# A change to a kernel

A Trainium2 kernel in Tile. Each change is traced through the code before it is run; then its result is given, and at the end why.

## The inputs

From the reference program:

~~~python
D_MODEL = 1024
BATCH = 1
SEQ = 512
DEPTH = 2
RW_HEADS = 8
RW_HEAD_DIM = 64
RW_WIDTH = RW_HEADS * RW_HEAD_DIM
RW_DECAY_RANK = 64
RW_ICLR_RANK = 64
RW_GATE_RANK = 128
RW_COLS = 3 * RW_WIDTH + RW_DECAY_RANK + RW_ICLR_RANK + RW_GATE_RANK
RW_GN_EPS = 64e-5
RET_HEADS = 4
RET_QK_DIM = 64
RET_V_DIM = 128
RET_QK_WIDTH = RET_HEADS * RET_QK_DIM
RET_V_WIDTH = RET_HEADS * RET_V_DIM
RET_COLS = 2 * RET_QK_WIDTH + 2 * RET_V_WIDTH
RET_CHUNK = 128
ROPE_BASE = 10000.0
SG_GROUPS = 4
SG_CHUNK = 128
SG_WIDTH = 512
SG_GROUP_DIM = SG_WIDTH // SG_GROUPS
SG_COLS = 2 * SG_WIDTH
N_BRANCH = 3
BRANCH_WIDTH = 512
GATE_COLS = N_BRANCH * D_MODEL
IN_COLS = RW_COLS + RET_COLS + SG_COLS + GATE_COLS
D_FF = 2816
CONV_WIDTH = 3
EPS = 1e-6
kernel_name = "hybrid_rwkv7_retention_sgu_gated_merge"
~~~

The reference program's inputs, by name, type and shape:

~~~text
x: float32 [1, 512, 1024]
norm1_g: float32 [2, 1024]
w_in: float32 [2, 1024, 7424]
rw_mu: float32 [2, 1792]
rw_w0: float32 [2, 512]
rw_w_up: float32 [2, 64, 512]
rw_a0: float32 [2, 512]
rw_a_up: float32 [2, 64, 512]
rw_g_up: float32 [2, 128, 512]
rw_k_k: float32 [2, 512]
rw_k_a: float32 [2, 512]
rw_r_k: float32 [2, 8, 64]
rw_lnx_g: float32 [2, 8, 64]
rw_lnx_b: float32 [2, 8, 64]
sg_ln_g: float32 [2, 512]
sg_ln_b: float32 [2, 512]
sg_w_s: float32 [2, 4, 128, 128]
sg_b: float32 [2, 4, 128]
w_branch: float32 [2, 3, 512, 1024]
w_out: float32 [2, 1024, 1024]
norm2_g: float32 [2, 1024]
ffn_w_up: float32 [2, 1024, 5632]
ffn_conv_w: float32 [2, 3, 5632]
ffn_conv_b: float32 [2, 5632]
ffn_w_down: float32 [2, 2816, 1024]
final_g: float32 [1024]
~~~

## The kernel

This version passes the check below. Parts that the changes do not touch are left out, as marked.

~~~python
import math
from contextlib import ExitStack, nullcontext, suppress
import numpy as np
import concourse.bass as bass
from concourse import mybir
F32 = mybir.dt.float32
F32R = mybir.dt.float32r
AF = mybir.ActivationFunctionType
ALU = mybir.AluOpType
AX = mybir.AxisListType
ADD, SUB, MUL, POW, MAX = ALU.add, ALU.subtract, ALU.mult, ALU.pow, ALU.max
L = 2
D = 1024
S = 512
NC = 4
NFF = 22
DFF = 2816
RWC, RETC, SGC = 1792, 1536, 1024
NU, NR, NFP = 31, 16, 39
FIRST = (12, 4, 0, 8)
FILL = (36, 2, 1)
KEPT = 6
PRE = {(0, "f", 2): 0, (0, "f", 4): 1, (0, "f", 6): 2, (0, "f", 8): 3, (0, "d", 0): 4, (0, "d", 1): 5, (0, "d", 2): 6, (0, "d", 3): 7,
       (0, "d", 4): 8, (0, "d", 5): 9, (0, "d", 6): 10}
SEQ = "0 H 0 S 0 U S U S 0 S 0 0 S 2 2 Y 0 0 2 1 2 1 2 1 2 1 2 1 2 1 1 1"
NRAW = 3
AHEAD = {None: 2, "p": 4, "r": 3, "f": 3, "u": 5, "q": 4}
DEEP = 6
EXP_HALF = math.exp(-0.5)
PC = {}
# ... lines 31 to 35 left out
NPC = _o
CC = {}
# ... lines 38 to 41 left out
NCC = _o
class Emit:
    def __init__(self, ctx, tc, a, plan=None):
# ... lines 45 to 48 left out
        tp = lambda n, b, **k: ctx.enter_context(tc.tile_pool(name=n, bufs=b, **k))
# ... lines 50 to 58 left out
    def nm(self, s):
        self.cnt += 1
        return f"{s}_{self.cnt}"
    def u(self, shape=(128, 512), dt=F32, n="u"):
        return self.up.tile(list(shape), dt, name=self.nm(n), tag="u")
    def acc(self, shape=(128, 512)):
        return self.pa.tile(list(shape), F32, name=self.nm("acc"), tag="acc")
    def sm(self, shape=(128, 512)):
        return self.ps.tile(list(shape), F32, name=self.nm("sm"), tag="sm")
    def small(self, shape, n="s", bufs=None):
        kw = {} if bufs is None else {"bufs": bufs}
        return self.sp.tile(list(shape), F32, name=self.nm(n), tag=n, **kw)
    def rw(self, shape, n, bufs):
        return self.rwp.tile(list(shape), F32, name=self.nm(n), tag=n, bufs=bufs)
    def r(self, shape=(128, 512), dt=F32, n="r"):
        return self.rg.tile(list(shape), dt, name=self.nm(n), tag="r")
    def unit(self, name, l, i, c0, n=512):
        at = len(self.used)
        self.used.append((name, l, i, c0, n, self.pool))
        if self.plan is None:
            self.load(self.used[at])
            self.part(self.used[at])
            return self.parts.pop()
        assert self.plan[at] == self.used[at]
        done = 0
        while self.npart < len(self.plan):
            u = self.plan[self.npart]
            if u[5] == "p" and done > 1 and self.npart > at:
                break
            done += 1
            if self.npart > at and (self.npart - at > AHEAD[u[5]] or u[5] == "f" and self.fp is None):
                break
            while self.nraw < len(self.plan) and self.nraw < self.npart + (DEEP if self.plan[self.nraw][5] in ("q", "u") else NRAW):
                self.load(self.plan[self.nraw])
            self.part(u)
        return self.parts.pop(0)
    def kept(self, i):
        if self.keep:
            self.tc.keep_in_program_order(i)
    def load(self, u, queue=None):
        name, l, i, c0, n, _ = u
        raw = self.u(n="wr") if u[5] in ("q", "u") and self.nraw % 2 else self.wp.tile([128, 512], F32, name=self.nm("wr"), tag="wr", bufs=NRAW)
        src = self.tsum[i] if name == "tsum" else self.a[name][l, i]
        with self.tc.high_priority():
            self.kept((queue or self.nc.sync).dma_start(raw[:, :n], src[:, c0:c0 + n]))
        self.raws.append(raw)
        self.nraw += 1
    def part(self, u):
        raw, n, pool = self.raws.pop(0), u[4], u[5]
        self.turn = (self.turn + 1) % 5 if pool in ("p", "q") else 4
        if pool is None or self.turn < 3:
            hi, lo = [self.wp.tile([128, 512], F32R, name=self.nm(t), tag=t, bufs=3) for t in ("wh", "wl")]
        else:
            hi, lo = [{"f": self.f, "r": self.r, "u": self.u, "p": self.u, "q": self.u}[pool](dt=F32R, n=t) for t in ("sh", "sl")]
        with self.tc.high_priority() if pool in (None, "p", "q") else nullcontext():
            self.kept(self.nc.scalar.copy(hi[:, :n], raw[:, :n]))
            self.kept(self.nc.vector.tensor_tensor(lo[:, :n], raw[:, :n], hi[:, :n], op=SUB))
        self.parts.append((hi, lo))
        self.npart += 1
    def split(self, src, al=None):
        al = al or self.u
        hi, lo = al(dt=F32R, n="hi"), al(dt=F32R, n="lo")
        self.nc.scalar.copy(hi, src)
        self.nc.vector.tensor_tensor(lo, src, hi, op=SUB)
        return hi, lo
    def mm3(self, ps, w, x, start, stop, **kw):
        (wh, wl), (xh, xl) = w, x
        def mm(*x, **y):
            i = self.nc.tensor.matmul(*x, **y, **kw)
            if self.pin:
                self.tc.keep_in_program_order(i)
        mm(ps, wh, xl, start=start, stop=False)
        mm(ps, wh, xh, start=False, stop=False)
        mm(ps, wl, xh, start=False, stop=stop)
    def matF(self, ps, w, xs):
        for _ in self.matFg(ps, w, xs):
            pass
    def matFg(self, ps, w, xs):
        K = len(xs)
        for k0 in range(0, K, 4):
            nk = min(4, K - k0)
            hi, lo = self.unit(*w[:3], w[3] + k0 * 128, nk * 128)
            for j in range(nk):
                k = k0 + j
                sl = slice(j * 128, j * 128 + 128)
                self.mm3(ps, (hi[:, sl], lo[:, sl]), xs[k], k == 0, k == K - 1)
            yield
    def colF(self, l, idx):
        ps = self.acc()
        self.matF(ps, ("wall", l, idx, 0), self.h)
        return ps
    def supK(self, l, idx):
        pss = [self.acc() for _ in range(NC)]
        for k in range(8):
            w = self.unit("wall", l, idx + k // 2, k % 2 * 512)
            xh, xl = self.h[k]
            for c in range(NC):
                cs = slice(c * 128, c * 128 + 128)
                self.mm3(pss[c], (xh[:, cs], xl[:, cs]), w, k == 0, k == 7)
            if k < 7:
                yield
        return pss
    def supT(self, l, idx):
        w = []
        for cs in ((0, 1), (2, 3)):
            pss = [self.acc() for _ in cs]
            for k in range(8):
# ... lines 166 to 168 left out
                for ps, c in zip(pss, cs):
                    self.mm3(ps, (xh[:, c * 128:c * 128 + 128], xl[:, c * 128:c * 128 + 128]), w[k], k == 0, k == 7)
                if cs[0] and k in (2, 5):
                    yield None, None
            for c in cs:
                yield c, pss[c % 2]
    def norm_z(self, st, xj, gname):
        g = self.p(gname, len(st["z"]))
        hi, lo = self.u(dt=F32R, n="hi"), self.u(dt=F32R, n="lo")
        if self.keep and not st["z"]:
            self.kept(self.nc.vector.tensor_scalar(hi, xj, g, None, op0=MUL))
        else:
            self.kept(self.nc.scalar.activation(hi, xj, AF.Copy, scale=g))
        self.kept(self.nc.vector.scalar_tensor_tensor(lo, xj, g, hi, op0=MUL, op1=SUB))
        st["z"].append((hi, lo))
    def norm_sq(self, st, xj):
        sq = self.u(n="sq")
        self.kept(self.nc.scalar.activation(sq, xj, AF.Square))
        if st["acc"] is not None:
            self.kept(self.nc.vector.tensor_tensor(sq, st["acc"], sq, op=ADD))
        st["acc"] = sq
    def turned(self, o, T, t, q):
        self.nc.vector.transpose(T.rearrange("p (f j d) -> p j f d", j=4, d=32), t.rearrange("p (j f d) -> p j f d", j=4, d=32))
        d = self.trip(T, q)
        for f in range(4):
            q.dma_start(o[32 * f:32 * f + 32, :].rearrange("d (a x) -> d a x", a=4), d[:, f * 128:f * 128 + 128].rearrange("(a d) x -> d a x", d=32))
    def trip(self, t, q):
        d = self.dp.tile([128, 512], F32, name=self.nm("tr"))
        q.dma_start(d, t)
        return d
    def presum(self, l, stage, m):
        if self.pre:
            q, b = self.pre.pop()
            V = self.nc.vector
# ... lines 203 to 206 left out
            for p, t in zip((7, 5, 6, 4), (b[3], b[1], b[0], b[2])):
                self.tsum[q, p] = self.dp.tile([128, 512], F32, name=self.nm("ts"))
                self.nc.gpsimd.dma_start(self.tsum[q, p], t)
        q = PRE.get((l, stage, m))
        if q is not None:
            b = self.fpre.pop(0) if stage == "f" else [self.u(n="pre") for _ in range(4)]
            for i, t in enumerate(b):
                self.nc.gpsimd.dma_start(t, self.a["wdt"][0, 2 * q + i // 2][:, i % 2 * 512:i % 2 * 512 + 512])
            self.pre.append((q, b))
    def norm_new(self):
        return {"z": [], "acc": None}
    def norm_stats(self, st):
        nc = self.nc
        pt = self.sm((128, 4))
        for c in range(NC):
            self.tc.keep_in_program_order(nc.tensor.matmul(pt[:, c:c + 1], st["acc"][:, c * 128:c * 128 + 128], self.c("ones")[:, 0:1], start=True, stop=True))
        ms = self.small((128, 4), "ms")
        nc.vector.tensor_scalar(ms, pt, 1.0 / D, 1e-6, op0=MUL, op1=ADD)
        self.rsT = self.small((128, 4), "rs")
        nc.gpsimd.tensor_tensor(self.rsT, ms, self.c("mhalf")[:, 0:4], op=POW)
    def norm_rows(self):
        pb = self.sm()
        for c in range(NC):
            self.tc.keep_in_program_order(self.nc.tensor.transpose(pb[:, c * 128:c * 128 + 128], self.rsT[:, c:c + 1].to_broadcast([128, 128]), self.c("ident")))
        self.rsF = self.small((128, 512), "rsF", bufs=1)
        self.nc.scalar.copy(self.rsF, pb)
    def norm_bcast(self, st, cols):
        nc, po = self.nc, self.tc.keep_in_program_order
        hi, lo = st["sq"]
        pb = self.sm()
        po(nc.tensor.matmul(pb, self.ones, lo, start=True, stop=False))
        po(nc.tensor.matmul(pb, self.ones, hi, start=False, stop=True))
# ... lines 239 to 241 left out
        for c in range(NC):
            cs = slice(c * 128, c * 128 + 128)
            nc.vector.reciprocal(self.rsF[:, cs], rms[:, cs])
        if cols:
# ... lines 246 to 250 left out
    def firstK(self, st):
        self.h, self.pin = st["z"], True
        pss = [self.acc() for _ in FIRST]
        for k in range(8):
            if k == 6:
                self.norm_stats(st)
            elif k == 7:
                self.norm_rows()
            hi, lo = self.unit("wk0", 0, k, 0)
            cs = [slice(i * 128, i * 128 + 128) for i in range(NC)]
            if k == 0:
                for w, x in ((hi, 0), (hi, 1), (lo, 0)):
                    for ps, s in zip(pss, cs):
                        self.tc.keep_in_program_order(self.nc.tensor.matmul(ps, w[:, s], self.h[0][x], start=w is hi and x == 0, stop=False))
                continue
            for ps, s in zip(pss, cs):
# ... lines 267 to 269 left out
    def firstF(self, l, ids, st, at):
        self.h = st["z"]
        pss = [self.acc() for _ in ids]
        gs = [self.matFg(ps, ("wall", l, i, 0), self.h) for ps, i in zip(pss, ids)]
        self.pin = True
        for i, g in enumerate(gs + gs):
            if i == at:
                self.norm_bcast(st, l and ids[0] == 12)
            next(g)
        self.pin = False
        return pss
    def c(self, n):
        i = list(CC).index(n)
        end = list(CC.values())[i + 1] if i + 1 < len(CC) else NCC
        return self.con[:, CC[n]:end]
    def p(self, n, j):
        return self.pc[:, PC[n] + j:PC[n] + j + 1]
    def run(self):
        nc, tc, a, V = self.nc, self.tc, self.a, self.nc.vector
        self.con = self.cp.tile([128, NCC], F32, name="con")
        self.pre, self.tsum = [], {}
        self.rst = self.cp.tile([128, 512], F32, name="rst")
        self.bonesR = self.cp.tile([128, 128], F32R, name="bonesR")
        self.ones = self.cp.tile([128, 128], F32R, name="ones")
# ... lines 294 to 298 left out
        first = tc.tile_pool(name="x0", bufs=1)
        x0 = first.__enter__().tile([128, 520], F32, name="x0g", tag="x0g")
# ... lines 301 to 303 left out
        with tc.high_priority():
            for j in range(8):
                q, o, i = (nc.scalar, xs[j], a["xT"][:, j, :]) if j in (1, 3) else (nc.sync, xs[j], a["xT"][:, j, :])
                tc.keep_in_program_order(q.dma_start(*((o, i) if j else (x0, a["x0g"]))))
                if self.plan and j in (0, 1, 2):
                    self.load(self.plan[self.nraw], nc.sync if j else nc.scalar)
        tc.keep_in_program_order(nc.scalar.copy(self.small((128, 1), "ms"), self.rst[:, 0:1]))
        tc.keep_in_program_order(nc.scalar.copy(self.ones, self.rst[:, 0:128]))
        for step in "z0 w z1 w z2 w z3 s0 s1 w z4 s2 z5 s3 w c z6 s4 w z7 s5 s6 s7 w w".split():
            if step == "w":
                if self.plan:
                    if self.nraw == self.npart:
                        self.load(self.plan[self.nraw])
                    self.part(self.plan[self.npart])
            elif step == "c":
                g1 = self.pc
                self.load_pc(0)
                tc.keep_in_program_order(nc.scalar.dma_start(self.con, a["con"]))
                self.pc, g1 = g1, self.pc
            elif step[0] == "z":
                self.norm_z(st, xs[int(step[1])], "n1")
            else:
# ... lines 326 to 343 left out
    def load_pc(self, l):
        self.pc = self.sp.tile([128, NPC], F32, name=self.nm("pc"), tag="pc")
        self.tc.keep_in_program_order(self.nc.scalar.dma_start(self.pc, self.a["pcols"][l]))
    def mixer(self, l, nst):
        self.pool = None
        with self.tc.tile_pool(name=f"rw{l}", bufs=1) as rp:
# ... lines 350 to 354 left out
        self.rp = self.tc.tile_pool(name=f"ff{l}", bufs=NFP)
# ... lines 356 to 375 left out
        for step in SEQ.split():
            if step == "S":
                ysg += self.ret_row(*next(rows))
            elif step == "H":
                self.ret_heads()
            elif step == "U":
                next(rest), next(rest)
            elif step == "Y":
                yret = self.ret_out()
            elif step == "0":
                mg.append(self.merge(l, 0, len(mg), yrw))
            elif step == "2":
                mg[m2] = self.merge(l, 2, m2, ysg, mg[m2])
                m2 += 1
# ... lines 390 to 392 left out
    def fillers(self, l):
        yield from self.gates(l)
        yield from self.ret_proj(l)
        self.ug = []
        yield from self.sgu_u(l, range(2))
    def gates(self, l):
        self.gd = {}
        for br in range(3):
            for m in range(8):
# ... lines 402 to 409 left out
                d = self.dp.tile([128, 512], F32, name=self.nm("gd"))
                self.nc.scalar.dma_start(d, t)
                self.gd[br, m] = d
                yield
    def fill(self, n, pin=False):
        self.pin = pin
        for _ in range(n):
            next(self.filler, None)
        self.pin = False
    def f(self, shape=(128, 512), dt=F32, n="a"):
        return self.fp.tile(list(shape), dt, name=self.nm(n), tag="a")
    def rwkv(self, l, nst):
        nc, V, A, a = self.nc, self.nc.vector, self.nc.scalar, self.a
        T, P = nc.tensor, nc.gpsimd
# ... lines 424 to 426 left out
        po = self.tc.keep_in_program_order if l == 0 else lambda i: i
# ... lines 428 to 438 left out
        for i in range(2):
            wua, s = self.u(n="wua"), self.u(dt=F32R, n="wus")
            self.tc.keep_in_program_order(nc.scalar.dma_start(wua, a["wua"][l, i]))
            A.copy(s, wua)
            Ws.append((wua, s))
        ready = dict(zip(FIRST, self.firstF(l, FIRST[:3], nst, 3) if l else self.firstK(nst)))
# ... lines 445 to 447 left out
        def col(m):
            ps = ready.pop(m) if m in ready else self.colF(l, m)
            p = self.r(n="rwp")
            V.tensor_tensor(p, ps, self.rsF, op=MUL)
            t = self.r(n="rwc")
            A.activation(t, p, AF.Identity, scale=omu[:, m:m + 1])
            V.scalar_tensor_tensor(t[:, 1:], p[:, :511], self.p("mu", m), t[:, 1:], op0=MUL, op1=ADD)
            return t
        wa = col(12)
        Xs = []
        for i in range(2):
# ... lines 459 to 465 left out
            hi, lo = self.u(dt=F32R, n="hi"), self.u(dt=F32R, n="lo")
            A.copy(hi, x)
            P.tensor_tensor(lo, x, hi, op=SUB)
            Xs.append((hi, lo))
        GB = self.rwp.tile([128, 32, 128], F32, name=self.nm("GB"))
        F = self.rwp.tile([128, 4, 8], F32, name=self.nm("F"))
        xb, U, St = [self.rwp.tile([128, 4, 64], F32, name=self.nm(n)) for n in ("XB", "U", "S")]
        hv, po = [slice(0, 64), slice(64, 128)], self.tc.keep_in_program_order
        X, Y, BK, Vf, bv = [], [], [], [], []
        kc, rc = [], []
        def cols3(m):
            kc.append(col(4 + m))
            rc.append(col(m))
            Vf.append(col(8 + m))
        def prep(m):
            k, r, v = kc[m], rc[m], Vf[m]
            ms = slice(m * 128, m * 128 + 128)
            pL, pA = self.sm(), self.sm()
            for o, w, (xh, xl) in zip((pL, pA), Ws, Xs):
                T.matmul(o, w[:, ms], xl, start=True, stop=False)
                T.matmul(o, w[:, ms], xh, start=False, stop=True)
            x, y = [self.rw((128, 8, 128), n, 4) for n in ("X", "Y")]
            bk = self.rw((128, 8, 2, 64), "bk", 4)
# ... lines 489 to 499 left out
            Eout = ci
            A.activation(q8(Eout), cx[:, :, 1:65], AF.Exp, scale=-1.0)
            A.activation(cx, cx, AF.Exp)
            Ein, Eex = cx[:, :, 1:65], cx[:, :, 0:64]
            f = F[:, m, 0:7]
            V.reciprocal(f, cx[:, 1:8, 0])
            V.tensor_tensor(f, f, cx[:, 0:7, 64], op=MUL)
            A.activation(tha, pA, AF.Tanh, scale=0.5, bias=haw[:, m:m + 1])
            V.tensor_tensor(x[:, :, 64:128], q8(r), Ein, op=MUL)
            V.scalar_tensor_tensor(x[:, :, 0:64], q8(k), self.p("kk", m), Eex, op0=MUL, op1=MUL)
            V.scalar_tensor_tensor(kkn, tha, 1.0, k, op0=ADD, op1=MUL)
            A.activation(tha, tha, AF.Identity, scale=hka[:, m:m + 1], bias=oka[:, m:m + 1])
            V.scalar_tensor_tensor(bk[:, :, 0, :], q8(kkn), nkk[:, m:m + 1], q8(Eout), op0=MUL, op1=MUL)
            kp = k
            V.tensor_tensor(kp, k, tha, op=MUL)
            V.tensor_tensor(bk[:, :, 1, :], q8(kp), q8(Eout), op=MUL)
            V.transpose(tha, ksq)
            V.tensor_reduce(pr[:, m], tha.rearrange("p (j r) -> p j r", r=32), axis=AX.X, op=ADD)
            for g in range(2):
                pB, pK = [self.sm((128, 4, 128)) for _ in range(2)]
                for j in range(4):
                    c = 4 * g + j
                    for h in range(2):
                        i = T.matmul(pK[hv[1 - h], j, :], bk[hv[h], c, 1, :], x[hv[h], c, :], start=True, stop=True)
                        if c or h:
                            po(i)
                        po(T.matmul(pB[hv[h], j, :], bk[hv[h], c, 0, :], x[hv[h], c, :], start=True, stop=True))
                A.copy(GB[:, 8 * m + 4 * g:8 * m + 4 * g + 4, :], pB)
                A.copy(y[:, 4 * g:4 * g + 4, :], pK)
            for h in range(2):
                yr, gr = y[hv[h]].rearrange("p c (a t) -> p c a t", a=2), GB[hv[h], 8 * m:8 * m + 8, 64:128]
                P.affine_select(yr, yr, [[0, 8], [1, 2], [1, 64]], ALU.is_ge, 0.0, base=-1, channel_multiplier=-1)
                P.affine_select(gr, gr, [[0, 8], [1, 64]], ALU.is_ge, 0.0, base=0, channel_multiplier=-1)
            X.append(x); Y.append(y); BK.append(bk)
        def bonus(m):
            kp, r, v = kc[m], rc[m], Vf[m]
            V.scalar_tensor_tensor(kp, r, self.p("rk", m), kp, op0=MUL, op1=MUL)
            kh, kl = self.split(kp, self.r)
            pbn = self.sm()
            po(T.matmul(pbn, self.bonesR, kl, start=True, stop=False))
            po(T.matmul(pbn, self.bonesR, kh, start=False, stop=True))
            V.tensor_tensor(kp, v, pbn, op=MUL)
            bv.append(kp)
        if l == 0:
            self.tc.keep_in_program_order(V.memset(self.rst[:, 0:512:64], 0.0))
            self.tc.keep_in_program_order(A.copy(self.bonesR, self.c("bones")))
        cols3(0)
        if l:
            self.pool = "p"
        cols3(1)
        self.pool = "p"
        prep(0)
        cols3(2)
        bonus(0)
        prep(1)
        cols3(3)
        bonus(1)
        prep(2)
        gd = col(13)
        bonus(2)
        prep(3)
        bonus(3)
        A.activation(gd, gd, AF.Tanh, scale=0.5)
        V.tensor_scalar(gd, gd, 0.5, 0.5, op0=MUL, op1=ADD)
        def turn(o, d, head):
            n = o.shape[1] // 2
            for h in range(2):
                for j in range(2):
                    r = 64 * head(h) + 32 * j
                    nc.sync.dma_start(o[r:r + 32, :].rearrange("d (e x) -> d e x", e=2), d[hv[h], j * n:j * n + n].rearrange("(e d) x -> d e x", d=32))
        def vturn(m):
            t, o = self.r(n="vT"), self.r(n="Vt")
            V.transpose(t.rearrange("p (j c d) -> p c j d", j=2, d=32), Vf[m].rearrange("p (c j d) -> p c j d", j=2, d=32))
            turn(o, self.trip(t, nc.sync), lambda h: 1 - h)
            Vf[m] = o
        def bturn(m, g):
            t, o = self.r(n="bkT"), self.r(n="bkS")
            V.transpose(t.rearrange("p (q c d) -> p c q d", c=4, d=32), BK[m][:, 4 * g:4 * g + 4].rearrange("p c a (e d) -> p c (a e) d", d=32))
            d = self.trip(t, nc.sync)
            for a in range(2):
                turn(o[:, 256 * a:256 * a + 256], d[:, 256 * a:256 * a + 256], lambda h: h ^ a)
            back.append((BK[m][:, 4 * g:4 * g + 4].rearrange("p c a (e d) -> p a c e d", d=32), o.rearrange("p (a e c d) -> p a c e d", a=2, e=2, d=32)))
        back = []
        vop = lambda R, m, c: Vf[m][R].rearrange("p (e c d) -> p e c d", e=2, d=32)[:, :, c, :]
        for m in range(4):
            vturn(m)
        for b in range(4):
            q, R, O = b % 2, slice(32 * b, 32 * b + 32), slice(32 * (b ^ 1), 32 * (b ^ 1) + 32)
            A.copy(sw[R], pr[O, :, q::2])
            V.tensor_tensor(n2[R], pr[R, :, q::2], sw[R], op=ADD)
        n2 = n2.rearrange("p m c -> p (m c)")
        V.tensor_scalar(n2, n2, 1e-24, None, op0=MAX)
        V.reciprocal(n2, n2)
        self.pool = None
        def turns():
            for m in range(4):
                bturn(m, 0)
        self.solve(GB, n2, turns)
        yT, mh = [], [(m, h) for m in range(4) for h in range(2)]
        def mm(o, l, r, start=False):
            po(T.matmul(o, l, r, start=start, stop=True, skip_group_check=True))
        while back:
            po(A.copy(*back.pop(0)))
        self.fill(1, True)
        self.fill(FILL[2], True)
        Q = self.sm((128, 2, 4, 64))
        for m, h in mh:
            mm(Q[hv[h], 1, m, :], Y[m][hv[1 - h], 0, 0:64], vop(hv[1 - h], m, 0), m == 0)
        for c in range(8):
            if c % 2 == 0:
                y = self.r(n="y")
            if c:
                self.fill(FILL[2], True)
            for i in range(2):
                if back and c > 1:
                    po(A.copy(*back.pop(0)))
                if c < 2:
                    bturn(2 * c + i, 1)
            P1 = self.sm((128, 2, 4, 64))
            for m, h in mh if c else ():
                mm(P1[hv[1 - h], 0, m, :], X[m][hv[h], c, 64:128], St[hv[h], m, :], m == 0)
                mm(Q[hv[h], 1, m, :], X[m][hv[h], c, 0:64], St[hv[h], m, :])
            V.tensor_copy(xb, Q[:, 1])
            self.fill(FILL[2], True)
            Q = self.sm((128, 2, 4, 64)) if c < 7 else None
            for i in (0, 4, 5, 6, 7, 1, 2, 3):
                for h in range(2):
                    m, o = i % 4, 1 - h
                    if c < 7 and i < 4:
                        mm(Q[hv[h], 0, m, :], BK[m][hv[o], c, 1, :], vop(hv[o], m, c), m == 0)
                    elif c < 7:
                        mm(Q[hv[h], 1, m, :], Y[m][hv[o], c + 1, 0:64], vop(hv[o], m, c + 1))
                    if i < 4:
                        mm(P1[hv[h], 1, m, :], GB[hv[h], 8 * m + c, 0:64], xb[hv[h], m, :], c == m == 0)
                    else:
                        mm(P1[hv[o], 0, m, :], Y[m][hv[o], c, 64:128], vop(hv[o], m, c))
            A.copy(U, P1[:, 1])
            self.fill(FILL[2], True)
            for m, h in mh:
                mm(P1[hv[1 - h], 0, m, :], GB[hv[h], 8 * m + c, 64:128], U[hv[h], m, :])
                if c < 7:
                    mm(Q[hv[h], 0, m, :], BK[m][hv[h], c, 0, :], U[hv[h], m, :])
            if c < 7:
                f = F[:, :, c:c + 1].to_broadcast([128, 4, 64])
                if c == 0:
                    V.tensor_tensor(St, Q[:, 0], f, op=MUL)
                else:
                    V.tensor_tensor(St, St, Q[:, 0], op=ADD)
                    po(V.tensor_tensor(St, St, f, op=MUL))
            py = P1[:, 0]
            yr = hv[c % 2]
            for h in range(2):
                A.copy(y[yr].rearrange("p (m h d) -> p m h d", h=2, d=64)[:, :, h, :], py[hv[1 - h]])
            if c % 2 == 0:
                continue
            h8 = lambda t: t.rearrange("p (h d) -> p h d", d=64)
            s1 = self.small((128, 8), "s1")
            V.tensor_reduce(s1, h8(y), axis=AX.X, op=ADD)
            V.tensor_scalar(s1, s1, 1.0 / 64, None, op0=MUL)
            V.tensor_tensor(h8(y), h8(y), s1.unsqueeze(2).to_broadcast([128, 8, 64]), op=SUB)
            sq = self.r(n="ysq")
            A.activation(sq, y, AF.Square)
            s2 = self.small((128, 8), "s2")
            V.tensor_reduce(s2, h8(sq), axis=AX.X, op=ADD)
            V.tensor_scalar(s2, s2, 1.0 / 64, 64e-5, op0=MUL, op1=ADD)
            rs = self.small((128, 8), "rs8")
            nc.gpsimd.tensor_tensor(rs, s2, self.c("mhalf")[:, 0:8], op=POW)
            V.tensor_tensor(h8(y), h8(y), rs.unsqueeze(2).to_broadcast([128, 8, 64]), op=MUL)
            o = self.r(n="yF")
            self.turned(o, self.r(n="yt"), y, nc.sync)
            yT.append(o)
        return yT, bv, gd
    def rwkv_out(self, l, yT, bv, gd):
        nc, V, A, T, a = self.nc, self.nc.vector, self.nc.scalar, self.nc.tensor, self.a
        gw, gx = self.split(self.gup, self.f), self.split(gd, self.f)
        self.yrw = []
        for m in range(4):
            ms = slice(m * 128, m * 128 + 128)
            t = self.f(n="yF")
            for c in range(NC):
                q = lambda x: x.rearrange("p (a d) -> p a d", d=32)
                A.activation(q(t[:, 128 * c:128 * c + 128]), yT[c].rearrange("p (a j d) -> p a j d", j=4, d=32)[:, :, m, :], AF.Identity, scale=self.p("lg", m), bias=self.p("lb", m))
            V.tensor_tensor(t, t, bv[m], op=ADD)
            pg = self.sm()
            self.mm3(pg, (gw[0][:, ms], gw[1][:, ms]), gx, True, True)
            V.tensor_tensor(t, t, pg, op=MUL)
            self.yrw.append(self.split(t, self.f))
            yield
    def solve(self, G, n2, then):
        V, A, T = self.nc.vector, self.nc.scalar, self.nc.tensor
        flat = lambda t: t.rearrange("p t s -> p (t s)")
        po = self.tc.keep_in_program_order
        grp = [slice(32 * i, 32 * i + 32) for i in range(4)]
        def diag(d):
            for i, R in enumerate(grp):
                g = G[R, :, 32 * (i % 2):32 * (i % 2) + 32]
                o, s = (d[R], g) if d is GD else (g, d[R])
                if i < 2:
                    A.copy(o, s)
                else:
                    self.nc.gpsimd.tensor_copy(o, s)
        GD = self.rw((128, 32, 32), "cs", 3)
        diag(GD)
        for h in range(2):
            self.nc.gpsimd.memset(G[64 * h + 32:64 * h + 64, :, 0:32], 0.0)
        NS = self.rw((128, 32, 32), "cs", 3)
        TS = self.rw((128, 32, 32), "cs", 3)
        TMP = self.rwp.tile([128, 288], F32, name=self.nm("TMP"))
        V.memset(TS, 0.0)
        V.memset(flat(TS)[:, 0:1024:33], 1.0)
        V.transpose(NS, GD.rearrange("p u t -> p t u"))
        nu = TMP[:, 256:288]
        V.transpose(nu, n2)
        V.tensor_tensor(NS, NS, nu.unsqueeze(1).to_broadcast([128, 32, 32]), op=MUL)
        for k in range(31):
            r, c = 31 - k, k + 1
            tmp = TMP[:, :r * c].rearrange("p (r c) -> p r c", c=c)
            V.tensor_tensor(tmp, NS[:, k + 1:, k:k + 1].to_broadcast([128, r, c]),
                            TS[:, k:k + 1, :c].to_broadcast([128, r, c]), op=MUL)
            V.tensor_tensor(TS[:, k + 1:, :c], TS[:, k + 1:, :c], tmp, op=ADD)
        V.tensor_tensor(TS, TS, nu.unsqueeze(2).to_broadcast([128, 32, 32]), op=MUL)
        TD = self.rw((128, 32, 32), "cs", 3)
        for e in (slice(0, 16), slice(16, 32)):
            V.transpose(TD[:, :, e].rearrange("p u s -> p s u"), TS[:, :, e].rearrange("p t s -> p s t"))
        then()
        lo = [slice(64 * h, 64 * h + 32) for h in range(2)]
        hi = [slice(64 * h + 32, 64 * h + 64) for h in range(2)]
        self.fill(FILL[0] - 1)
        TT = self.rw((128, 32, 32), "cs", 3)
        for e in (slice(0, 16), slice(16, 32)):
            po(V.transpose(TT[:, :, e].rearrange("p u t -> p t u"), TS[:, e]))
        diag(TT)
        self.fill(1)
        zs = [self.r((128, 16, 32), n="zs") for _ in range(2)]
        z = [[self.sm((128, 16, 32)) for _ in range(2)] for _ in range(2)]
        for g, i in [(g, i) for g in range(2) for i in range(16)]:
            for h in range(2):
                po(T.matmul(z[g][h][(hi, lo)[i % 2][h], i, :], G[lo[h], 16 * g + i, 32:64], TD[lo[h], 16 * g + i, :], start=True, stop=True))
        for g in range(2):
            for h in range(2):
                for e in range(2):
                    (V.tensor_copy if h else A.copy)(zs[g][hi[h], e::2], z[g][h][(hi, lo)[e][h], e::2])
        self.fill(FILL[1], True)
        pt = [[self.sm((128, 16, 32)) for _ in range(2)] for _ in range(2)]
        for g, i in [(g, i) for g in range(2) for i in range(16)]:
            for h in range(2):
                po(T.matmul(pt[g][h][(lo, hi)[i % 2][h], i, :], zs[g][hi[h], i, :], TT[hi[h], 16 * g + i, :], start=True, stop=True))
        for g in range(2):
            for h in range(2):
                for e in range(2):
                    (V.tensor_copy if h else A.copy)(G[lo[h], 16 * g + e:16 * g + 16:2, 32:64], pt[g][h][(lo, hi)[e][h], e::2])
    def ret_proj(self, l):
        nc, V, A, a = self.nc, self.nc.vector, self.nc.scalar, self.a
        g, tabs = self.supK(l, 14), []
        for i in range(7):
# ... lines 755 to 788 left out
    def tabs(self, l, c):
        t = [self.u((128, 2, 256), n="tab") for _ in range(2)]
        for i in range(2):
            self.nc.gpsimd.dma_start(t[i], self.a["rot"][:, i, c:c + 2, :])
        return t
    def rotate(self, l, qs, tabs):
        nc, V, a, po = self.nc, self.nc.vector, self.a, self.tc.keep_in_program_order
# ... lines 796 to 811 left out
    def ret_heads(self):
        A, V = self.nc.scalar, self.nc.vector
        self.qF, self.kF = [], []
        for c in range(NC):
            t = self.r((128, 4, 4, 32), n="qF")
            A.copy(t, self.qk[c].rearrange("p (a j d) -> p j a d", j=4, d=32))
            t = t.rearrange("p j a d -> p j (a d)")
            self.qF.append(t[:, 0:2])
# ... lines 820 to 827 left out
    def ret_row(self, read, score, gates=()):
        nc, V, A, T, po = self.nc, self.nc.vector, self.nc.scalar, self.nc.tensor, self.tc.keep_in_program_order
        hv = [slice(0, 64), slice(64, 128)]
        out = [self.sgu_out(g) for g in gates]
        R, X, hd = self.R, [self.sm((128, 4, 128)) for _ in range(2)], [(j, h) for j in range(2) for h in range(2)]
        new = [True, True]
        def mm(h, i, lhsT, rhs, stop=True):
            po(T.matmul(X[h][:, i, :], lhsT, rhs, start=new[h], stop=stop, skip_group_check=True))
            new[h] = False
        if read is not None:
            v, g = self.vt[read], self.yg[read]
            for j, h in hd:
                i = 2 * j + h
                mm(h, j, self.sc[:, j, h, :], v[:, 128 * i:128 * i + 128], read == 0)
            for j, h in hd if read else ():
                mm(h, j, self.qF[read][hv[h], j, :], self.Rc[hv[h], j, :])
        if score is not None:
            for j, h in hd:
                mm(h, 2 + j, self.kF[score][hv[h], j, :], self.qF[score][hv[h], j, :])
        if read is not None:
            y = self.u((128, 2, 2, 128), n="ry")
            for h in range(2):
                A.copy(y[:, :, h, :], X[h][:, 0:2, :])
        if score is not None:
            sc = self.u((128, 2, 2, 128), n="sc")
            rm = self.c("rmask").rearrange("p (j h i) -> p j h i", h=2, i=128)
# ... lines 854 to 856 left out
            if score < NC - 1:
                kd, v = self.kd.pop(0), self.vt[score]
                pk = self.sm((128, 2, 128))
                for j, h in hd:
                    i = 2 * j + h
                    po(T.matmul(pk[hv[h], j, :], kd[:, i, :], v[:, 128 * i:128 * i + 128], start=j == 0, stop=True, skip_group_check=True))
                Rn = self.small((128, 2, 128), "R")
                for j in range(2):
# ... lines 865 to 868 left out
                self.R = Rn
        if read is not None:
            y = y.rearrange("p j h e -> p (j h) e")
            sq = self.u((128, 4, 128), n="rsq")
# ... lines 873 to 882 left out
    def ret_out(self):
        out = []
        for h in range(4):
            pt = self.sm()
            for c in range(NC):
                self.tc.keep_in_program_order(self.nc.tensor.transpose(pt[:, c * 128:c * 128 + 128], self.yg[c][:, h * 128:h * 128 + 128], self.c("ident")))
            out.append(self.split(pt, self.f))
        return out
    def sgu_v(self, l):
        nc, V, A, a = self.nc, self.nc.vector, self.nc.scalar, self.a
        self.vg = []
        for c, ps in self.supT(l, 30):
            if ps is None:
                yield
                continue
# ... lines 898 to 910 left out
    def sgu_u(self, l, gs):
        for g in gs:
            pu = self.acc()
            f = self.matFg(pu, ("wall", l, 26 + g, 0), self.h)
            next(f)
            yield
            next(f)
            ug = self.u(n="sgu")
            self.nc.vector.tensor_tensor(ug, pu, self.rsF, op=MUL)
            self.nc.scalar.activation(ug, ug, AF.Gelu)
            self.ug.append(ug)
            yield
    def sgu_bias(self):
        nc, V = self.nc, self.nc.vector
        bs = self.bs
        pb = self.sm((128, 4, 128))
        for i in (1, 0):
            nc.tensor.matmul(pb, self.ones, self.wsp[i], start=i == 1, stop=i == 0)
        for g in range(4):
            V.scalar_tensor_tensor(bs[:, g, :], pb[:, g, :], self.p("sb", g), bs[:, g, :], op0=MUL, op1=ADD)
    def sgu_out(self, g):
        V, T = self.nc.vector, self.nc.tensor
        pm = self.sm((128, 4, 128))
        for c in range(NC):
            self.tc.keep_in_program_order(T.matmul(pm[:, c, :], self.vg[c][:, g * 128:g * 128 + 128], self.ws[:, g, :], start=True, stop=True))
        t = self.u((128, 4, 128), n="sgm")
        V.scalar_tensor_tensor(t, pm, self.p("sg", g), self.bs[:, g, :].unsqueeze(1).to_broadcast([128, 4, 128]), op0=MUL, op1=ADD)
        t2 = t.rearrange("p c i -> p (c i)")
        V.tensor_tensor(t2, t2, self.ug[g], op=MUL)
        return self.split(t2, self.f)
    def merge(self, l, br, m, y, sum=None, add=None):
        nc = self.nc
        t = self.f(n="gth")
        nc.gpsimd.dma_start(t, self.gd[br, m])
        ps = self.acc()
        self.matF(ps, ("wall", l, 58 + br * 4 + m // 2, m % 2 * 512), y)
        nc.vector.scalar_tensor_tensor(t, t, 1.0, ps, op0=ADD, op1=MUL)
        if sum is None:
            return t
        (add or nc.gpsimd).tensor_tensor(sum, sum, t, op=ADD)
        return sum
    def wout(self, l, mg, xd, st):
        nc, V = self.nc, self.nc.vector
# ... lines 954 to 964 left out
    def ffn_up(self, l, st, x):
        nc, V, A = self.nc, self.nc.vector, self.nc.scalar
        nt = [0]
        self.xt = []
        def at(**kw):
            nt[0] += 1
            return (self.f if nt[0] <= NFP else self.r)(dt=F32R, n="ah")
# ... lines 972 to 975 left out
        for i in range(NFF):
            if l == 0 and i % 2 == 0 and 2 <= i <= 10:
                self.presum(l, "f", i)
            if x and i % 2 == 1 and i < 17:
                o = self.r(n="xt")
                self.turned(o, self.r(n="xT"), x[i // 2], nc.gpsimd)
                self.xt.append(o.rearrange("p (a c d) -> p c a d", c=4, d=32))
            cs = []
            self.keep = l == L - 1 and i > 1
            for j in (i, NFF + i):
                ps = first.pop(0) if first else self.colF(l, 78 + 2 * i + (j >= NFF))
# ... lines 987 to 1000 left out
            if l < L - 1:
                act.append(self.split(th, at))
            elif i % 2 == 0:
                even = th
            else:
# ... lines 1006 to 1010 left out
    def halves(self, a, b, q, at):
        V, P, h = self.nc.vector, self.nc.gpsimd, [slice(0, 256), slice(256, 512)]
        s, d = [self.wp.tile([128, 512], F32, name=self.nm(t), tag=t, bufs=3) for t in ("wh", "wl")]
        ab = self.dp.tile([128, 512], F32, name=self.nm("ab"))
        if q % 2 == 0:
            self.s4 = self.dp.tile([128, 512], F32, name=self.nm("s4"))
# ... lines 1017 to 1024 left out
    def ffn_down(self, l, act, x, st):
        nc, V = self.nc, self.nc.vector
        self.load_pc(l + 1)
        xd = []
        for m in range(8):
# ... lines 1030 to 1034 left out
            d = self.dp.tile([128, 512], F32, name=self.nm("xd"))
# ... lines 1036 to 1039 left out
    def last(self, act):
        nc, V, A, P, po = self.nc, self.nc.vector, self.nc.scalar, self.nc.gpsimd, self.tc.keep_in_program_order
        Q, H = NFF // 2, [slice(0, 512), slice(512, 1024)]
# ... lines 1043 to 1045 left out
        def unit(p, q):
            if p > 3:
                return self.unit("tsum", 0, (q, p), 0)
            return self.unit("wdt", 0, 2 * q + (p > 1), 512 * (p == 3))
        def prod(ps, x, at, r, w, first, end, **kw):
            cs = slice(at + 128 * r, at + 128 * r + 128)
            self.mm3(ps, (x[0][:, cs], x[1][:, cs]), w, first, end, **kw)
        def fetch(src, n):
            o = self.u(n="sp")
            po(nc.sync.dma_start(o[:, :n], src[:, :n]))
            return o, n
        def both(o, n):
            hi, lo = self.f(dt=F32R, n="hi"), self.f(dt=F32R, n="lo")
            po(A.copy(hi[:, :n], o[:, :n]))
            po(V.tensor_tensor(lo[:, :n], o[:, :n], hi[:, :n], op=SUB))
            return hi, lo
        def side(i):
            if i % 4 == 1 and i // 4 < Q:
                raws.append(fetch(act[i // 4][2], 512))
            if i % 8 == 3 and i // 8 < 5:
                raws.append(fetch(act[i // 4 + 1][3], 512))
            if i == 42:
                raws.append(fetch(act[Q - 1][3], 256))
            if i >= 8 and i % 4 == 0:
                ab.append(both(*raws.pop(0)))
            if i >= 10 and i % 8 == 2 and len(s4) < 5:
                s4.append(both(*raws.pop(0)))
        def half(ps):
            t = self.u(n="e")
            po(A.activation(t, ps, AF.Copy, scale=0.5))
            return t
        def addx(ps, h, c):
            y = self.r(n="v")
            for j in range(4):
                v = lambda t: t[:, 128 * j:128 * j + 128].rearrange("p (a d) -> p a d", d=32)
                x = self.xt[4 * h + j][:, c]
                V.scalar_tensor_tensor(v(y), v(ps), 0.5, x, op0=MUL, op1=ADD)
            return y
        def plus(y, ps, z):
            return V.scalar_tensor_tensor(y, ps, 0.5, z, op0=MUL, op1=ADD)
        def square(y, s):
            return A.activation(self.u(n="sq")[:, 0:y.shape[1]], y, AF.Square, accum_out=s)
        def factor(s, b):
            rs = self.small((128, 1), "frs", 4)
            po(A.activation(rs, s, AF.Sqrt, scale=1.0 / D, bias=b))
            po(V.reciprocal(rs, rs))
            return rs
        pss = {p: [(self.acc if p in (7, 5) else self.sm)() for _ in range(2)] for p in (7, 5, 6, 4)}
        self.pool, ab, s4, e1, f0, raws, n = "q", [], [], [], [], [], 0
        for q in range(Q):
            self.keep = q > 1
            s, t = act[q][:2]
            for p in (7, 5, 6, 4) if q < Q - 1 else (6, 7, 5, 4):
# ... lines 1099 to 1102 left out
                for r in range(2):
                    prod(pss[p][r], x, at, r, w, q == 0, q == Q - 1)
                if q == Q - 1 and p in (6, 7):
                    for r in range(2):
                        (e1 if p == 6 else f0).append(half(pss[p][r]))
            if q == 1:
                for h in range(2):
                    nc.gpsimd.dma_start(fg[h], self.a["fgr"][:, H[h]].to_broadcast([128, 512]))
        out, out3 = {1: pss[6], 2: [self.acc() for _ in range(2)]}, [[self.acc()], [self.acc(), self.sm()]]
        parts = [(slice(0, 512),), (slice(0, 256), slice(256, 512))]
        def go3(q, r, i, w):
            h, (x, at) = parts[r][i], (s4[q // 2], q % 2 * 256 + 128 * r)
            ps = out3[r][i][:, 0:h.stop - h.start]
            self.mm3(ps, (x[0][:, at:at + 128], x[1][:, at:at + 128]), (w[0][:, h], w[1][:, h]), q == 0, q == Q - 1)
            return ps
        def go(p, q, r, w):
            if p == 3:
                for i in range(r + 1):
                    go3(q, r, i, w)
                return
            prod(out[p][r], ab[q], 256 * (p - 1), r, w, q == 0 and p > 1, q == Q - 1, skip_group_check=p == 1)
        v = {}
        for q in range(Q):
            w = unit(1, q)
            if q == 0:
                ab.append(both(*raws.pop(0)))
            elif q == 2:
                ab.append(both(*raws.pop(0)))
            elif q == 4:
                s4.append(both(*raws.pop(0)))
            for r in range(2):
                go(1, q, r, w)
            if q < 2:
                v[2, q], v[3, q] = addx(pss[5][q], 1, 2 + q), addx(pss[5][q], 1, q)
            elif q < 4:
                v[1, q - 2] = addx(pss[4][q - 2], 0, q)
            elif q < 6:
                y, r = e1[q - 4], q - 4
                for j in range(4):
# ... lines 1142 to 1145 left out
        def post(i):
            r, at = i % 2, i // 2
            if at < 1:
                plus(f0[r], out[1][r], f0[r])
            elif i < 6:
                y = v[1 + r, at - 1]
                V.tensor_tensor(y, y, f0[at - 1], op=ADD)
                square(y, s1[at - 1] if r else ss[:, 1 + at:2 + at])
            elif i == 7:
                for c in range(2):
                    V.tensor_scalar(bias[:, 2 + c:3 + c], ss[:, 2 + c:3 + c], 1.0 / D, 1e-6, op0=MUL, op1=ADD)
            elif i == 8:
                for c in range(2):
                    rs.append(self.small((128, 1), "frs", 4))
                    A.activation(rs[c], s1[c], AF.Sqrt, scale=1.0 / D, bias=bias[:, 2 + c:3 + c])
            elif i == 10:
                for c in range(2):
                    V.reciprocal(rs[c], rs[c])
            elif 10 < i < 15:
                c, h = (i - 11) // 2, (i - 11) % 2
                y = v[1 + h, c]
# ... lines 1167 to 1173 left out
        for q in range(Q - KEPT):
# ... lines 1175 to 1178 left out
            if q < 2:
                plus(v[0, q], out[1][q], v[0, q])
                plus(v[3, q], out[1][q], v[3, q])
            elif q < 4:
                y, b = v[0, q - 2], ss[:, q - 2:q - 1]
                plus(y, out[2][q - 2], y)
# ... lines 1185 to 1206 left out
_INV_FREQ = [float.fromhex(s) for s in (
# ... lines 1208 to 1240 left out
def _chunks(w):
    K, N = w.shape
    return w.reshape(K // 128, 128, N // 128, 128).transpose(2, 1, 0, 3).reshape(N // 128, 128, K)
def _tblock(w):
    return w.reshape(4, 2, 128, 512).transpose(0, 2, 1, 3).reshape(4, 128, 1024)
def _cols(v):
    return v.reshape(-1, 128).T
# ... lines 1248 to 1283 left out
def kernel(**inputs):
# ... lines 1285 to 1289 left out
    for last in (False, True):
        nc = _bacc.Bacc("TRN2", target_bir_lowering=False, num_devices=1)
        args = {n: nc.dram_tensor(n, v.shape, F32, kind="ExternalInput").ap() for n, v in arrays.items()}
        args["out"] = nc.dram_tensor("out", (NC, 128, D), F32, kind="ExternalOutput").ap()
        with suppress(_Noted), _tile.TileContext(nc, schedule_with_timeline_sim=True) as tc, ExitStack() as ctx:
            e = Emit(ctx, tc, args, plan)
            e.run()
            plan = e.used
            if not last:
                raise _Noted
    r = _run(nc, [arrays], core_ids=[0])
# ... lines 1301 to 1303 left out
~~~

## The check

Each version is built for the chip and then run in the instruction-level simulator with its race detector on. The run must end, and the outputs must be finite and agree with the reference within bounds. A version can fail by a data race, a semaphore race, a deadlock, NaN or inf, wrong values, a read of memory that it has not written, or a refusal by the build. The simulator fills memory that was never written with NaN and refuses most reads of bytes that still belong to an earlier tile. Tile gives a tile its slot at its first write; tiles of one tag take their slots in the order in which the code first writes them, while other ready work may be reordered; a deadlock over slots is found when the kernel is built. The race detector takes semaphore waits and drains, with what follows from them, as order. Queue order serves between TensorE's matmuls and transposes, except in the row-tile case below; on another engine it does not order a compute instruction's write after an earlier compute instruction's read, whatever the distance. It also counts as data races, when nothing orders them, two engines on one PSUM bank and 32-partition quadrant, reads included; two matmuls from different row tiles of one tiling mode into one bank and quadrant; and two Pool instructions in which different Q7 cores both read or both write the same 16 partitions, the cores being counted from each operand's start partition. A wait on an engine's compute instruction covers its earlier compute instructions. Most reads of SBUF or PSUM bytes last written under another tensor's name are refused, padding included.

## Change 1, to the kernel above

~~~diff
--- before.py
+++ after.py
@@ -605,40 +605,51 @@
         Q = self.sm((128, 2, 4, 64))
         for m, h in mh:
             mm(Q[hv[h], 1, m, :], Y[m][hv[1 - h], 0, 0:64], vop(hv[1 - h], m, 0), m == 0)
+        pairs = [slice(0, 2), slice(2, 4)]
+        def inner(c, P1, Qn, ms):
+            for m, h in mh[2 * ms.start:2 * ms.stop]:
+                o = 1 - h
+                if c < 7:
+                    mm(Qn[hv[h], 1, m, :], Y[m][hv[o], c + 1, 0:64], vop(hv[o], m, c + 1), m == 0)
+                mm(P1[hv[o], 0, m, :], Y[m][hv[o], c, 64:128], vop(hv[o], m, c), c == m == 0)
+        def middle(c, P1, Qn, ms):
+            for m, h in mh[2 * ms.start:2 * ms.stop]:
+                o = 1 - h
+                if c < 7:
+                    mm(Qn[hv[h], 0, m, :], BK[m][hv[o], c, 1, :], vop(hv[o], m, c))
+                mm(P1[hv[h], 1, m, :], GB[hv[h], 8 * m + c, 0:64], xb[hv[h], m, :])
+            po(A.copy(U[:, ms], P1[:, 1, ms]))
+        def outer(c, P1, Qn, ms):
+            for m, h in mh[2 * ms.start:2 * ms.stop]:
+                mm(P1[hv[1 - h], 0, m, :], GB[hv[h], 8 * m + c, 64:128], U[hv[h], m, :])
+                if c < 7:
+                    mm(Qn[hv[h], 0, m, :], BK[m][hv[h], c, 0, :], U[hv[h], m, :])
         for c in range(8):
             if c % 2 == 0:
                 y = self.r(n="y")
             if c:
-                self.fill(FILL[2], True)
+                self.fill(2 * FILL[2], True)
             for i in range(2):
                 if back and c > 1:
                     po(A.copy(*back.pop(0)))
                 if c < 2:
                     bturn(2 * c + i, 1)
             P1 = self.sm((128, 2, 4, 64))
-            for m, h in mh if c else ():
-                mm(P1[hv[1 - h], 0, m, :], X[m][hv[h], c, 64:128], St[hv[h], m, :], m == 0)
-                mm(Q[hv[h], 1, m, :], X[m][hv[h], c, 0:64], St[hv[h], m, :])
-            V.tensor_copy(xb, Q[:, 1])
+            for ms in pairs:
+                for m, h in mh[2 * ms.start:2 * ms.stop] if c else ():
+                    mm(P1[hv[1 - h], 0, m, :], X[m][hv[h], c, 64:128], St[hv[h], m, :], m == 0)
+                    mm(Q[hv[h], 1, m, :], X[m][hv[h], c, 0:64], St[hv[h], m, :])
+                po(V.tensor_copy(xb[:, ms], Q[:, 1, ms]))
+            if c == 0:
+                self.fill(FILL[2], True)
+            Qn = self.sm((128, 2, 4, 64)) if c < 7 else None
+            for part in (inner, middle):
+                for ms in pairs:
+                    part(c, P1, Qn, ms)
             self.fill(FILL[2], True)
-            Q = self.sm((128, 2, 4, 64)) if c < 7 else None
-            for i in (0, 4, 5, 6, 7, 1, 2, 3):
-                for h in range(2):
-                    m, o = i % 4, 1 - h
-                    if c < 7 and i < 4:
-                        mm(Q[hv[h], 0, m, :], BK[m][hv[o], c, 1, :], vop(hv[o], m, c), m == 0)
-                    elif c < 7:
-                        mm(Q[hv[h], 1, m, :], Y[m][hv[o], c + 1, 0:64], vop(hv[o], m, c + 1))
-                    if i < 4:
-                        mm(P1[hv[h], 1, m, :], GB[hv[h], 8 * m + c, 0:64], xb[hv[h], m, :], c == m == 0)
-                    else:
-                        mm(P1[hv[o], 0, m, :], Y[m][hv[o], c, 64:128], vop(hv[o], m, c))
-            A.copy(U, P1[:, 1])
-            self.fill(FILL[2], True)
-            for m, h in mh:
-                mm(P1[hv[1 - h], 0, m, :], GB[hv[h], 8 * m + c, 64:128], U[hv[h], m, :])
-                if c < 7:
-                    mm(Q[hv[h], 0, m, :], BK[m][hv[h], c, 0, :], U[hv[h], m, :])
+            for ms in pairs:
+                outer(c, P1, Qn, ms)
+            Q = Qn
             if c < 7:
                 f = F[:, :, c:c + 1].to_broadcast([128, 4, 64])
                 if c == 0:
~~~

### Trace

1. The diff is one hunk in the chunk loop of `rwkv`. Its parts, in order:
- It adds `pairs`, `inner`, `middle` and `outer`. They touch the PSUM tiles `P1` and `Qn` (tag `sm`), plus `U`, `xb`, `GB`, `BK`, `Y` and `Vf`.
- The loop-head fill for c>0 becomes `2 * FILL[2]` = 2.
- The `St` matmuls and the copy into `xb` are split into m=0,1 and m=2,3.
- The fill after the `xb` copy remains for c=0 only.
- The next Q tile is named `Qn`, with `Q = Qn` after `outer`. The `start` flags move, and the copy into `U` is split by pair.

2. Geometry. `P1` and `Q` are (128,2,4,64) fp32, 2048 bytes per partition, one bank each. `mh` = (0,0),(0,1),(1,0),(1,1),…,(3,1). `mh[0:4]` is m=0,1 and `mh[4:8]` is m=2,3, so coverage is complete. `hv[0]` is quadrants 0–1 and `hv[1]` is quadrants 2–3. A matmul's row tile follows the operands' start partition, and its column tile follows the output's.

3. Written-bits. The Trainium skill, "PSUM — Partial Sum Buffer", states that a start matmul clears the bits of the whole bank on the quadrants it writes. A later matmul without start overwrites where the bit is clear.
- `Qn`: the first writes are `inner` (0,0) and (0,1), into `Qn[hv[0],1,0]` and `Qn[hv[1],1,0]` with `m == 0`. That is one start per half, before anything else. `middle` writes `Qn[:,0]` on clear bits, `outer` adds, and the next trip's `St` matmul adds to `Q[:,1]`.
- `P1`, c=0: `c == m == 0` starts `P1[hv[1],0,0]` and `P1[hv[0],0,0]` in `inner`, the first writes. `middle` overwrites `P1[:,1]`.
- `P1`, c=3 and c=7: the `St` matmul starts at m=0 in the first pair only, and `inner` adds. At c=7 `Qn` is None and every use is under `c < 7`.

The sums equal the old ones.

4. Writers before readers. `xb[:, 0:2]` and `xb[:, 2:4]` are written before `middle` reads them. `U[:, ms]` is written in `middle` before `outer`. `St` is first read at c=1, after the c=0 update from `Q[:, 0]`, which is now `Qn`. No unwritten read appears. VectorE and ScalarE may read fp32 PSUM slices.

5. Reader against TensorE on one bank. `V.tensor_copy(xb[:, 0:2], Q[:,1,0:2])` is followed by matmuls into `Q[:,1,2:4]`, the same bank. `A.copy(U[:,0:2], P1[:,1,0:2])` is followed by matmuls into `P1[:,1,2:4]`. Can they overlap? Tile serialises same-bank pairs of two engines within one tensor, so each later matmul waits on the copy. This suspicion closes.

6. Row tiles per bank half. Within one tensor, two TensorE instructions get queue order only, and the check counts matmuls from different row tiles of one tiling mode in one bank and quadrant as a race when nothing orders them. For output half `hv[h]`, the rows used are:
- `Q`: `St` matmul rows h; `inner` rows o; `middle` rows o; `outer` rows h.
- `P1`: `St` matmul (output `hv[1-h]`, rows h) opposite rows; `inner` (output `hv[o]`, operands `hv[o]`) same rows; `middle` same rows; `outer` opposite rows.

All are K=64, M=64, one tiling mode. The row changes are P1 `St`→`inner`, P1 `middle`→`outer`, and Qn `middle`→`outer`. Qn `outer`→next `St` matmul keeps rows h. Each change needs a wait that follows from completion of the earlier matmul.

7. P1 `St`→`inner` in the old code. The first matmul into `P1` after the `St` group was i=0, `mm(P1[hv[h],1,m], GB…, xb[hv[h], m])`. It reads `xb`, so it waits on the VectorE copy, which waited on the last `St` matmul into `Q`. That one wait covered every `St` write into `P1`, which explains the order `(0, 4, 5, 6, 7, 1, 2, 3)`. This wait is removed from that position.

8. The same change in the new code, c=1. TensorE program order:
- pair 0 `St` matmuls; VectorE copy A waits on the last of them, `Q[hv[1],1,1]`.
- pair 1: `P1[hv[1],0,2]` (rows 0), then `Q[hv[0],1,2]`, which waits on copy A by step 5. From here all pair-0 matmuls are covered.
- the rest of pair 1: `P1[hv[0],0,2]` (rows 64), `P1[hv[1],0,3]` (rows 0), `P1[hv[0],0,3]` (rows 64); copy B waits on these.
- no fill, since `if c == 0` fails.
- `inner` (0,0): `Qn[hv[0],1,0]`, then `P1[hv[1],0,0]` with `Y[0][hv[1]]`, rows 64.

`P1[hv[1],0,3]` came from rows 0 into the same bank and quadrants 2–3. Does anything make `inner` wait on copy B? Its operands are `Y` and `Vf`, written long before. It reads neither `xb` nor `Q`.

9. Could the slot of `Qn` supply the wait? `Qn`'s first write waits for the release of an earlier `sm` tile. The pool size is set in `__init__`, which is left out. The printed `solve` writes four `z` tiles before any is read, so likely at least four slots exist. `Q` and `P1` hold two. The previous trip's `P1` is released by the `y` copies, which depend on `outer` of c−1, not on the `St` matmuls of c. Older tiles are released earlier still. Only reuse of `Q`'s own slot, released after copy B, would order the pair, and nothing printed forces that while other slots are free. `xb` is first read in `middle`, after all eight `inner` writes into `P1`. The pair is therefore unordered, at c=1 first and likewise for c=2…6. At c=7 no `Qn` exists, so `inner` opens directly with `P1[hv[1],0,0]` behind the `St` group, with no slot wait possible. The race is certain there.

10. `middle`→`outer`. `outer` pair 0 writes `P1` after the second `A.copy`, which reads that bank, so it waits on it. That copy waited on the last `middle` matmul, `P1[hv[1],1,3]`, and a wait covers earlier TensorE instructions, including the `Qn` writes. Both changes of row tile here are ordered.

11. Fills and slots. Old count in the loop: 2 at c=0, 3 for c>0. New count: 2 at c=0, 2+1 = 3 for c>0, so the filler sequence and the `unit` plan keep their length. The filler bodies are partly left out. Two live `sm` tiles plus `Qn` match the old need. `po` on copies A and B and the `U` copies points forward in program order, so no cycle shows.

12. Weighing. Values, written-bits and cross-engine bank use hold (steps 3–5, 10). The remaining fault is steps 8–9: matmuls from row tiles 0 and 64 write the same `P1` bank and quadrants with queue order only. It is expected at c=1 and cannot be closed at c=7 on any schedule. The forecast is a reported data race.

Verdict before the run: it fails with a data race (chance of passing: 6 in 100).

### Result

The version failed with a data race.

~~~text
PsumBankConflict: PSUM bank conflict (core 0): PE WRITE(sm_511_2566) and the earlier PE WRITE(sm_511_2566) both use PSUM bank 7, partitions 64-95, and nothing orders them: the earlier instruction is PE instruction #1226 and engine PE is only synchronized with PE instructions through #1221. PSUM collision: two Tensor Engine matmuls from different row tiles (stationary operands at SBUF partitions 0 and 64, tiling mode 64x64) write the same PSUM bank quadrant (partitions 64-127 and 64-127) without ordering. The PE array runs different row tiles of one tiling mode concurrently; on trn2 this is NRT error 1004 (PSUM_COLLISION) at 4 or more fp32 columns per matmul and silently wrong sums at 1-2 columns.
Prior Instruction I-2580 :  PE Matmult out=[dt.float32@sm_511_2566_set+32960:[[512, 64], [1, 64]]] in=[dt.float32@S_100_399_set+192:[[256, 64], [1, 64]], dt.float32@X_244_1098_set+192:[[1024, 64], [1, 64]]] start_tensor_calc=False stop_tensor_calc=True tile_size=(64, 64) tile_position=(0, 64) 
Current Instruction I-2587 :  PE Matmult out=[dt.float32@sm_511_2566_set+32768:[[512, 64], [1, 64]]] in=[dt.float32@Vt_258_1180_set+32800:[[512, 64], [256, 2], [1, 32]], dt.float32@Y_143_562_set+65728:[[1024, 64], [1, 64]]] start_tensor_calc=False stop_tensor_calc=True tile_size=(64, 64) tile_position=(64, 64) 
~~~

## Trying a fix

Steps 8 and 9 found this: #1226 is the `St` write `P1[hv[1],0,3]` at c=1 (row tile 0), I-2587 is `inner`'s `P1[hv[1],0,0]` (row tile 64), and #1221 ends pair 0. Copy A's existing wait must cover every `P1` `St` write.

~~~diff
--- before.py
+++ after.py
@@ -636,7 +636,8 @@
                     bturn(2 * c + i, 1)
             P1 = self.sm((128, 2, 4, 64))
+            for m, h in mh if c else ():
+                mm(P1[hv[1 - h], 0, m, :], X[m][hv[h], c, 64:128], St[hv[h], m, :], m == 0)
             for ms in pairs:
                 for m, h in mh[2 * ms.start:2 * ms.stop] if c else ():
-                    mm(P1[hv[1 - h], 0, m, :], X[m][hv[h], c, 64:128], St[hv[h], m, :], m == 0)
                     mm(Q[hv[h], 1, m, :], X[m][hv[h], c, 0:64], St[hv[h], m, :])
                 po(V.tensor_copy(xb[:, ms], Q[:, 1, ms]))
~~~

All eight `P1` writes now precede the pair-0 writes into `Q`. Copy A waits on the last of those, and the first pair-1 write into `Q` waits on copy A through the shared bank, so `inner` follows completed `St` writes, at c=7 too. Starts, sums, fills and tile counts stay. The remaining risk is a row change hidden until now, chiefly `middle` to `outer`, or a fault in left-out filler code; both look unlikely. Chance of passing: 88 in 100.

The patched version passed the check.

The pass confirms that the wait on copy A, once it comes after all eight `P1` `St` writes, orders them before `inner`; it bears on the simulator's check, as the patched version was not run on a chip. The patch cures the fault with a real wait and adds none: the split by pairs and the early `inner` stay. Copy A now also follows the four pair-1 `P1` writes, so that part of the overlap is given up.

## Why change 1 failed

The rule is in the message, and the Trainium skill, "PSUM — Partial Sum Buffer", agrees: unordered matmuls from different row tiles of one tiling mode into one bank and quadrant raise error 1004 at four or more fp32 columns. These matmuls write 64 columns each, so a run of the failing version on the chip could end in that error (not run). Before the change, the first `P1` matmul after the `St` group read `xb` and so waited on a copy behind the whole group.

The trace in hindsight. Step 8 decided it by naming the pair of writes that the message reports, and step 7 named the lost `xb` wait. Step 9 left open, at c=1, whether the slot of `Qn` supplies a wait, since the pool size stands in the left-out `__init__`; the message settles that it did not. The race expected at c=7 was not reached in the failing run. Steps 5 and 10 hold: the patched version relies on the bank wait of step 5 and keeps the waits of step 10, and it passed.

To carry over. When matmuls that share a PSUM bank are reordered, list the row tile of each write per bank, quadrant and tiling mode, and at every change of row tile within one tiling mode find a wait, direct or by way of another engine, or an explicit drain, that covers the last earlier write. Moving the matmul that read a copied operand can remove the only such wait.
